# A change to a kernel

A Trainium2 kernel in raw Bass. Each change is traced through the code before it is run; then its result is given, and at the end why.

## The inputs

From the reference program:

~~~python
D_MODEL = 1024
BATCH = 1
SEQ = 256
DEPTH = 2
CHUNK = 64
Q_BLOCK = 128
N_A_LAYERS = DEPTH // 2
N_B_LAYERS = DEPTH - N_A_LAYERS
RWKV_HEAD = 64
RWKV_HEADS = D_MODEL // RWKV_HEAD
DECAY_LORA = 64
ICLR_LORA = 64
GATE_LORA = 160
LNX_EPS = 64e-5
MLA_HEADS = 16
QK_NOPE = 64
QK_ROPE = 32
V_HEAD = 64
Q_LORA = 384
KV_LORA = 256
ROPE_THETA = 10000.0
NEG_INF = -1e30
D_FF = 2816
CONV_W = 3
NORM_EPS = 1e-6
ROPE_THETA_2 = 500000.0
ROPE_FRACTION = 4
N_MIXERS = 2
DIFF_HEAD_DIM = 64
DIFF_HEADS = D_MODEL // (2 * DIFF_HEAD_DIM)
DIFF_V_DIM = 2 * DIFF_HEAD_DIM
DSA_HEAD_DIM = 64
DSA_HEADS = D_MODEL // DSA_HEAD_DIM
DSA_Q_RANK = D_MODEL // 4
IDX_HEADS = 8
IDX_DIM = 64
TOPK_MAX = 256
D_FF_2 = 4 * D_MODEL
N_DIFF_LAYERS = (DEPTH + 1) // 2
N_DSA_LAYERS = DEPTH // 2
_drawn_inputs = setup_inputs
def setup_inputs(seed=0):
    out = dict(first_inputs(seed))
    for name, value in second_inputs(seed + 1).items():
        if name != "x":
            out[name + "_2"] = value
    return out
def setup_inputs(seed=0):
    import zlib
    import numpy as np
    out = dict(_drawn_inputs(seed))
    spreads = {}
    factors = {'ffn_conv_b': 4.873,
     'a_w1': 6.473,
     'a_w2': 6.807,
     'norm_mix_2': 4.338,
     'norm_mlp_2': 3.507,
     'diff_q_norm_2': 8.0,
     'diff_k_norm_2': 8.0,
     'diff_lam_q1_2': 4.913,
     'diff_lam_k1_2': 8.0,
     'diff_subln_2': 5.899,
     'dsa_cq_norm_2': 7.153,
     'dsa_q_norm_2': 8.0,
     'dsa_k_norm_2': 8.0}
    for name, (base, spread) in spreads.items():
        noise = np.random.default_rng([zlib.crc32(name.encode()), seed]).standard_normal(out[name].shape)
        drawn = base * np.exp(spread * noise) if base else spread * noise
        out[name] = __import__('jax').numpy.asarray(drawn.astype(out[name].dtype))
    for name, factor in factors.items():
        out[name] = (out[name] * factor).astype(out[name].dtype)
    return out
~~~

## The kernel

This version passes the check below. Parts that the changes do not touch are left out, as marked.

~~~python
from contextlib import ExitStack
import math
import numpy as np
import concourse.bass as bass
from concourse import mybir
F32 = mybir.dt.float32
F32R = mybir.dt.float32r
I32 = mybir.dt.int32
ALU = mybir.AluOpType
ACT = mybir.ActivationFunctionType
AX_X = mybir.AxisListType.X
P = 128
T = 256
NT = T // P
D = 1024
KT = D // P
# ... lines 17 to 20 left out
LORA = 64
GLORA = 160
# ... lines 23 to 39 left out
COLS = [("g0_mix", 8), ("g0_ffn", 8), ("g1_mix", 8), ("g_kv", 8), ("g1_ffn", 8), ("n0_mix", 8),
# ... lines 41 to 45 left out
CONSTS = [("ident", 128), ("eps", 2), ("blk16", 128), ("sel", 30), ("unit16", 16), ("amask", 384),
# ... lines 47 to 56 left out
def program(nc, d, out_d):
    COL, NCOL = offsets(COLS)
# ... lines 59 to 61 left out
    with ctx:
# ... lines 63 to 70 left out
        def sem(name):
            return ctx.enter_context(nc.semaphore(name))
        ps = ctx.enter_context(nc.psum_tensor("ps", [P, 8, 512], F32))
# ... lines 74 to 78 left out
        cols = sb("cols", [P, NCOL])
# ... lines 80 to 95 left out
        hTh = over("hTh", "hT", 0, [P, KT, T])
        def col(name, k):
            return cols[:, COL[name][0] + k:COL[name][0] + k + 1]
        def gcol(name, k):
            return col(name, 0 if name == "sub" else k)
        def colx(name, k):
            return cols[:, bass.ds(COL[name][0] + k, 1)]
# ... lines 103 to 108 left out
        ident = cst("ident")
        def mask(name):
            return masks[:, MASKS.index(name), :].bitcast(I32)
        class Carve:
            def __init__(self, at=0):
                self.at = at
            def __call__(self, n):
                a = self.at
                self.at += n
                assert self.at <= NAR, self.at
                return arena[:, a:a + n]
        con_in = sem("con_in")
        early_in = sem("early_in")
        kp = {n: sem("kp_" + n) for n in ["wh", "wl", "xh", "xl"]}
        const_in = sem("const_in")
        rows_in = sem("rows_in")
        picks_in = sem("picks_in")
        x_in = sem("x_in")
        a_loaded = [sem("a_loaded0"), sem("a_loaded1")]
# ... lines 128 to 142 left out
        tp_rdy = sem("tp_rdy")
        hv_rdy = sem("hv_rdy")
        ha_rdy = sem("ha_rdy")
# ... lines 146 to 187 left out
        dn = {n: sem("dn_" + n) for n in
              ["hi", "lo",
               "h2", "l2",
# ... lines 191 to 195 left out
        def std(name, n0, n):
            v = kview(name, n)
            return [(0, 4, n, v[:, 0:4, n0:n0 + n]), (4 * n, 4, n, v[:, 4:8, n0:n0 + n])]
        A = []
        a_at = {}
# ... lines 201 to 256 left out
        def tbank(name, i):
            if name == "n0":
                return i
            return 4 + (i + {"n2": J["din"][0], "n3": J["sin"][0]}.get(name, 0)) % 4
        TI = {n: i for i, n in enumerate(["n0", "o0", "nf0", "n1", "o1", "nf1", "n2", "o2", "nm0",
# ... lines 262 to 420 left out
        a_kvd, a_qd, a_qu = a_at["kvd"] % 2, a_at["qd"] % 2, [(a_at["qu"] + s) % 2 for s in range(2)]
# ... lines 422 to 489 left out
        PE_N = {(u, name): n + 1 for n, (u, name) in enumerate(
            [(u, name) for u, name, _ in ORDER if name != "sx"])}
        EV_N = {}
        for e in "va":
            for n, (u, name, _) in enumerate([o for o in ORDER if o[2] == e]):
# ... lines 495 to 505 left out
        @block.sync
        def _(sp):
            xd = d["x"].rearrange("(t p) n -> p t n", p=P)
            sp.dma_start(x[:, 0, :], xd[:, 0, :]).then_inc(x_in, 16)
            sp.dma_start(con[:, 0:EARLY], d["con"][:, 0:EARLY]).then_inc(early_in, 16)
            sp.dma_start(x[:, 1, :], xd[:, 1, :]).then_inc(x_in, 16)
            sp.dma_start(con[:, EARLY:], d["con"][:, EARLY:]).then_inc(con_in, 16)
            sp.dma_start(cols[:, :], d["cols"]).then_inc(con_in, 16)
            def load_a(i):
                if i >= 2:
                    s, v = a_last[i - 2]
                    sp.wait_ge(s, v)
                for off, k, n, src in A[i]:
                    dst = ringA[:, i % 2, off:off + k * n].rearrange("p (k n) -> p k n", k=k)
                    sp.dma_start(dst, src).then_inc(a_loaded[i % 2], 16)
            def ffn_loads(w, gate_up):
                n = INST.index(w)
                a0, g0 = a_at[w], G0[w]
                def load_a(ch, par=None):
                    par = ch if par is None else par
                    ap = (a0 + par) % 2
                    if isinstance(ch, int):
                        s, v = a_last[a0 + ch - 2]
                        sp.wait_ge(s, v)
                    else:
                        sp.wait_ge(al_rdy, ch * 2 + (S0[w] - 2))
                    dst = ringA[:, ap, :].rearrange("p (k j n) -> p k j n", k=KT, j=2)
                    if gate_up:
                        wi = d["ffn_w_in%d" % n].rearrange("(k p) m -> p k m", p=P)
                        for j in range(2):
                            sp.dma_start(dst[:, :, j, :], wi[:, :, bass.ds(ch * 256 + j * DFF, 256)]
                                         ).then_inc(a_loaded[ap], 16)
                    else:
                        wi = d["mlp_w1_%d" % (n - 2)].rearrange("(k p) m -> p k m", p=P)
                        dst = ringA[:, ap, :].rearrange("p (k n) -> p k n", k=KT)
                        for j in range(2):
                            sp.dma_start(dst[:, 4 * j:4 * j + 4, :],
                                         wi[:, 4 * j:4 * j + 4, bass.ds(ch * 512, 512)]
                                         ).then_inc(a_loaded[ap], 16)
                def step(ch, par):
                    bp = (g0 + par) % 2
                    if isinstance(ch, int) and ch < 2:
                        if ch == 0:
                            load_a(0)
                            load_a(1)
                            sp.wait_ge(m_rdy, 2 * MI[w])
                    else:
                        load_a(ch, par)
                        sp.wait_ge(bl_rdy, ch * 2 + (2 * g0 - 2))
# ... lines 555 to 559 left out
                    for j in range(2):
                        src = wo[bass.ds((ch * 2 + j) * kk_ * P, kk_ * P), :].rearrange(
                            "(k p) m -> p k m", p=P)
                        sp.dma_start(dst[:, j], src).then_inc(b_loaded[bp], 16)
                    if w == "mlp0" and isinstance(ch, int) and ch == 1:
                        sp.dma_start(s_uq, kview("w_uqi", 1536)).then_inc(uq_in, 16)
                chunk_walk(sp, w, step)
            load_a(0)
            load_a(1)
            for dst, src in [(w2_sb, d["a_w2"]), (a2_sb, d["a_a2"]), (g2a_sb, d["a_g2"][0:P, :]),
# ... lines 570 to 574 left out
                sp.dma_start(dst, src).then_inc(const_in, 16)
            for i in range(2, a_at["ffn0"]):
                load_a(i)
                if i == a_at["w_r"] + 1:
                    sp.wait_ge(job_rdy, J["az"][0] + 4)
                    sp.dma_start(picks, d["picks"]).then_inc(picks_in, 16)
            sp.wait_ge(*EV_N[7, "sx"])
            sp.dma_start(rows[:, 0:4 * D], d["rows"][:, 0:4 * D].to_broadcast([P, 4 * D])
                         ).then_inc(rows_in, 16)
            ffn_loads("ffn0", True)
            load_a(a_at["kvd"])
            load_a(a_at["qd"])
            sp.wait_ge(m_rdy, 2 * (MI["ffn0"] + 1))
            v = kview("kv_w_up", 2048)
            for k in range(2):
                sp.dma_start(kvuf[:, k * 2048:(k + 1) * 2048], v[:, k, :]).then_inc(dn["kvu"], 16)
# ... lines 591 to 599 left out
            for t in range(NT):
                sp.wait_ge(x_done, x_at(7, t))
                sp.dma_start(out_d.rearrange("(t p) n -> p t n", p=P)[:, t, :], x[:, t, :]
                             ).then_inc(out_done, 16)
            sp.wait_ge(out_done, 32)
        @block.tensor
        def _(pe):
            mm = nc.tensor.matmul
            def wait_a(i):
                pe.wait_ge(a_loaded[i % 2], 32 * (i // 2 + 1))
            def turn16(name):
                if name in ("o1", "o3"):
                    pe.wait_ge(pre["ov"], {"o1": 16, "o3": 40}[name])
                for t in range(NT):
                    if name in XN:
                        pe.wait_ge(xn_rdy, 2 * XN[name] + t + 1)
                    for k in range(KT):
                        o = (k % 2) * T + t * P
                        dst = ps[:, tbank(name, k // 2), o:o + P]
                        if name in LATE:
                            if k == 0:
                                pe.wait_ge(x_done, x_at(NI[name] - 1, t, 1 - t))
                            elif t and k == KT // 2:
                                pe.wait_ge(x_done, x_at(NI[name] - 1, t))
                            last = nc.tensor.transpose(dst, x[:, t, k * P:(k + 1) * P], ident)
# ... lines 625 to 636 stand in the diff
            def wait_hT(name):
                pe.wait_ge(hv_rdy, 4 * (TI[name] + 1))
                pe.wait_ge(ha_rdy, 4 * (TI[name] + 1))
            def job_bank(j):
# ... lines 641 to 657 left out
            def split_slot(a, banks, name=None, done=None, between=None):
                n = A[a][0][2]
                for half in range(2):
                    ks = range(4 * half, 4 * half + 4)
                    pe.wait_ge(ah_rdy, 2 * SPLIT[a] + half + 1)
                    def product(t, left, right, start=False, stop=False, ready=None, ks=ks):
                        for k in ks:
                            if ready is not None and name and t == 0 and k % 2 == 0:
                                pe.wait_ge(ready, 4 * TI[name] + k // 2 + 1)
                            ins = mm(ps[:, banks[t], 0:n], left[:, k, t * P:(t + 1) * P],
                                     right[:, half, (k % 4) * n:(k % 4) * n + n],
                                     start=(start and k == 0), stop=(stop and k == KT - 1))
                        return ins
                    if done is m_rdy and half == 1:
                        pe.wait_ge(al_rdy, 2 * SPLIT[a] + half + 1)
                        for t in range(NT):
                            product(t, hTh, Ah)
                            product(t, hTl, Ah)
                            product(t, hTh, Al, stop=True).then_inc(m_rdy, 1)
                        continue
                    if name and half == 0:
                        for k in ks:
                            for t in range(NT):
                                product(t, hTh, Ah, start=True, ready=ha_rdy, ks=[k])
                        pe.wait_ge(al_rdy, 2 * SPLIT[a] + 1)
                        for t in range(NT):
                            product(t, hTh, Al)
                        for t in range(NT):
                            last = product(t, hTl, Ah, ready=hv_rdy)
                    else:
                        for t in range(NT):
                            product(t, hTh, Ah, start=True, ready=ha_rdy)
# ... lines 690 to 692 left out
                        for t in range(NT):
                            last = product(t, hTh, Al, stop=True)
                            if half == 1 and done is not None:
                                last.then_inc(done, 1)
                    if half == 0 or done is None:
                        last.then_inc(a_used, 1)
                    if half == 0 and between is not None:
# ... lines 700 to 710 left out
            def ffn(w, nf):
                n = INST.index(w)
                g0 = G0[w]
                def first_of_all():
                    pe.wait_ge(ah_rdy, S0[w] + 1)
                    pe.wait_ge(al_rdy, S0[w] + 1)
                    for k in range(KT):
                        if k % 2 == 0:
                            pe.wait_ge(ha_rdy, 4 * TI[n_in] + k // 2 + 1)
                        for part in (Ah, Al):
                            for j in range(2):
                                mm(ps[:, j, 0:T], part[:, 0, k * T + j * P:k * T + j * P + P],
# ... lines 723 to 829 left out
            def block_rows(ch):
                pe.wait_ge(picks_in, 16)
                pe.wait_ge(wk["nblk"], ch + 1)
                for b, widths in enumerate(COLUMNS):
                    for w in widths:
                        i = BLK - 1 - w
                        _b, o, _w = REP[i]
                        last = mm(ps[:, b, o - 512 * b:o - 512 * b + H * w],
                                  picks[:, i * P:(i + 1) * P], nblk[:, :, i + 1:BLK],
# ... lines 839 to 844 stand in the diff
            a = a_at["lora"]
            wait_a(a)
            wl = 2 * LORA + GLORA
            j = J["lora"][0]
            b = job_bank(j)
            for i in range(2):
                xi = fm(MIXES[i][1])
                for k in range(KT):
                    if k % 4 == 0:
                        pe.wait_ge(xs_rdy, 2 * i + k // 4 + 1)
                    o = k * wl + i * LORA
# ... lines 856 to 860 left out
            for q, (o0, n) in enumerate([(2 * LORA, P), (2 * LORA + P, GLORA - P)]):
                for k in range(KT):
                    if q == 0 and k % 4 == 0:
                        pe.wait_ge(xs_rdy, 5 + k // 4)
                    o = k * wl + o0
# ... lines 866 to 868 left out
            for s in range(4):
                b = job_bank(J["k"][0] + s)
                for q in range(2):
                    for i, (w, v) in enumerate(((kwh[:, s % 2, :], kxh), (kwh[:, s % 2, :], kxl),
                                                (kwl[s % 2][:, :], kxh))):
                        if q == 0:
                            pe.wait_ge(*((kp["wh"], s + 1), (kp["xl"], 1), (kp["wl"], s + 1))[i])
# ... lines 876 to 920 left out
            for m, src in enumerate((bT, k2)):
                for jj in range(2):
                    b = job_bank(j)
                    for q in range(4):
                        k = 4 * jj + q
                        last = nc.tensor.transpose(ps[:, b, q * P:(q + 1) * P],
                                                   fm(src)[:, k, 0:P], ident)
# ... lines 928 to 1028 left out
            keep(3, 3)
            out_proj(0)
            keep(7, 7)
            turn16("nf0")
            ffn("ffn0", 1)
            def small_turn(b0, src, kts, n):
                pe.wait_ge(pre["tsm"], n)
                for k in range(kts):
                    for t in range(NT):
                        o = (k % 2) * T + t * P
                        last = nc.tensor.transpose(ps[:, b0 + k // 2, o:o + P],
                                                   src[:, t, k * P:(k + 1) * P], ident)
                last.then_inc(dn["turn"], 1)
            def down(i, b0, w, hi, lo, hi_rdy, lo_rdy):
                n0 = 0 if i == 0 else 4 * TI["n1"]
# ... lines 1044 to 1050 stand in the diff
                        pe.wait_ge(dn["lo"], i + 1)
                    for t in range(NT):
                        for k in range(KT):
                            if rdy is not None and t == 0 and k % 2 == 0:
# ... lines 1055 to 1062 stand in the diff
                    if rdy is not None:
                        pe.wait_ge(rdy, n[0] if rdy is dn["tl"] else n[1])
                    for j in range(4):
                        if rdy is None:
                            job_bank(j0 + j)
                        t, o = j % 2, cols_[j // 2]
                        for k in range(len(wh)):
                            last = mm(ps[:, bank(j0 + j), 0:w], left[:, k, t * P:(t + 1) * P],
                                      right[k][:, o:o + w],
                                      start=(right is wh and left is hi and k == 0),
                                      stop=(right is wl and k == len(wh) - 1))
                        if right is wl:
                            last.then_inc(job_rdy, 1)
            def heads_turn(s0, n, src, h0):
                for s in range(s0, s0 + n):
                    if s >= 4:
                        pe.wait_ge(dn["kto"], s - 3)
                    for i in range(4):
                        h, t = h0 + 2 * (s - s0) + i // 2, i % 2
                        last = nc.tensor.transpose(ps[0:QD, s % 4, i * P:(i + 1) * P],
                                                   src[:, t, h, :], ident)
                    last.then_inc(dn["kt"], 1)
            def turn_blocks(j0, blocks):
                for jj in range((len(blocks) + 1) // 2):
                    b = job_bank(j0 + jj)
                    for i in range(2 * jj, min(2 * jj + 2, len(blocks))):
                        src, w = blocks[i]
                        for t in range(NT):
                            o = (i % 2) * T + t * P
                            last = nc.tensor.transpose(ps[0:w, b, o:o + P], src(t), ident)
                    last.then_inc(job_rdy, 1)
            def attend(layer, qt, kt, v, dv, softs, values=None):
                _, pr, pT = soft(softs)
# ... lines 1096 to 1106 left out
                def turn(h):
# ... lines 1108 to 1116 left out
                    for i in range(3):
                        last = nc.tensor.transpose(ps[:, b, i * P:(i + 1) * P],
                                                   pr[:, (per * h) % 4, i * P:(i + 1) * P], ident)
# ... lines 1120 to 1135 left out
                for h in range(heads):
                    if diff and h == heads - 2:
                        keep(3, 3)
# ... lines 1139 to 1146 left out
            keep(6, 7)
            turn16("n1")
            down(0, 0, KV_LORA + QK_ROPE, h2h, h2l, dn["h2"], dn["l2"])
            down(1, 2, Q_LORA, hTh, hTl, ha_rdy, hv_rdy)
            pe.wait_ge(dn["hi"], 4)
# ... lines 1152 to 1158 left out
            for s in range(2):
                pe.wait_ge(dn["hi"], 5 + s)
                wh, wl = [[w[:, k * 768:(k + 1) * 768] for k in range(3)]
# ... lines 1162 to 1304 left out
        def _(act):
            chain = [0]
            A_ = nc.scalar.activation
# ... lines 1308 to 1334 left out
            def late_norm(name):
                for t in range(NT):
                    act.wait_ge(x_done, x_at(NI[name] - 1, t))
                    ins = A_(xn[:, t, :], x[:, t, :], ACT.Square, accum_out=st[:, t:t + 1])
                    if LATE[name] == 0:
                        ins.then_inc(rms_rdy, 1)
                        act.wait_ge(rms_rdy, 2 * NI[name] + t + 1)
                if LATE[name]:
                    link(ins)
                    A_(st[:, 2:4], st[:, 0:2], ACT.Sqrt, bias=eps, scale=1.0 / D).then_inc(rms_rdy, 2)
            def scaled(dst, p, t):
                return A_(dst, p, ACT.Copy, scale=st[:, 4 + t:5 + t])
            def turned(name, gain, gain2=None):
                n = TI[name]
                for k in range(4, 8):
# ... lines 1350 to 1353 left out
                    if gain:
                        A_(hT[:, k, :], src, ACT.Copy, scale=col(gain, k)).then_inc(ha_rdy, 1)
                    else:
                        nc.scalar.copy(hT[:, k, :], src).then_inc(ha_rdy, 1)
# ... lines 1358 to 1375 left out
            def turned_split(name, gain=None):
                n = TI[name]
                for b in range(4):
                    act.wait_ge(tp_rdy, 4 * n + b + 1)
                    if gain is None:
                        last = nc.scalar.copy(hTh[:, 2 * b:2 * b + 2, :].rearrange("p k t -> p (k t)"),
                                              ps[:, tbank(name, b), :])
                    for k in (2 * b, 2 * b + 1) if gain else ():
                        last = A_(hTh[:, k, :], ps[:, tbank(name, b), (k % 2) * T:(k % 2) * T + T],
                                  ACT.Copy, scale=gcol(gain, k))
                    last.then_inc(ha_rdy, 1)
            def round_slot(a, half):
                act.wait_ge(a_loaded[a % 2], 32 * (a // 2 + 1))
# ... lines 1389 to 1393 left out
            def round_a(w, ch, par, half):
                a0, g0 = a_at[w], G0[w]
                ap = (a0 + par) % 2
                act.wait_ge(a_loaded[ap], ch * 16 + (32 * ((a0 + par) // 2 + 1) - 16 * par))
# ... lines 1398 to 1411 left out
            def ffn(w, gelu, then=None):
                g0 = G0[w]
                round_b(w, 0, 0, 0)
                def step(ch, par):
                    last = isinstance(ch, int) and ch == NCH[w] - 1
                    for half in range(2):
# ... lines 1418 to 1420 left out
                        if last and half and then is not None:
                            round_slot(a_at[then], 0)
                        if gelu:
                            act.wait_ge(gc_rdy, n)
                            A_(ge[:, half, :], gc[:, half, :], ACT.Gelu_apprx_tanh
                               ).then_inc(ge_rdy, 1)
                        else:
                            act.wait_ge(f1_rdy, n)
                            act.wait_ge(h_rdy, n + -2)
                            if isinstance(ch, int) and ch + half == 0:
                                A_(rl[:, 0, :].rearrange("p (j t) -> p j t", j=2), ps[:, 0:2, 0:T],
                                   ACT.Relu).then_inc(ge_rdy, 1)
                            else:
                                A_(rl[:, half, :], ps[:, 4 + half, :], ACT.Relu).then_inc(ge_rdy, 1)
# ... lines 1435 to 1444 left out
            def turned_queries(put, qz, gain, n):
                act.wait_ge(pre["gt"], 1)
                act.wait_ge(qz_rdy, n)
                for s in range(4):
                    put(s, *[lambda p, i=i: A_(
                        pairs(qz)[64 * i:64 * i + 64, 2 * s:2 * s + 2, i, :],
                        p[64 * i:64 * i + 64, :].rearrange("p (k t) -> p k t", k=2),
                        ACT.Copy, scale=gain[64 * i:64 * i + 64, :])
# ... lines 1453 to 1457 left out
            def feature_copies(j, dst, parts):
                for s in parts:
# ... lines 1460 to 1465 left out
            def k_round(s):
                a = a_at["w_k"] + s // 2
                act.wait_ge(a_loaded[a % 2], 32 * (a // 2 + 1))
                if s >= 2:
                    act.wait_ge(job_rdy, J["k"][0] + s - 1)
                nc.scalar.copy(by_k(kwh[:, s % 2, :]), k_unit(s)).then_inc(kp["wh"], 1)
            act.wait_ge(early_in, 16)
            prime(ACT.Sqrt)
            norm("n0")
            act.wait_ge(con_in, 32)
            turned("n0", "g0_mix")
            for s in range(2):
                k_round(s)
            j = J["lora"][0]
            job(j, lambda p: A_(lT[0:LORA, 0:T], p[0:LORA, 0:T], ACT.Tanh),
                lambda p: nc.scalar.copy(lT[0:LORA, T:2 * T], p[0:LORA, T:2 * T]))
            act.wait_ge(xs_rdy, 8)
            nc.scalar.copy(kxh[:, :, :], fm(MIXES[3][1])).then_inc(kp["xh"], 1)
            job(j + 1, lambda p: A_(sigg[:, 0:T], p[:, 0:T], ACT.Sigmoid),
                lambda p: A_(sigg[0:GLORA - P, T:2 * T], p[0:GLORA - P, T:2 * T], ACT.Sigmoid))
# ... lines 1486 to 1490 left out
            A_(cs2[:, :, :, :], cs2[:, :, :, :], ACT.Sin).then_inc(wk["cs"], 1)
            feature_copies(J["k"][0], kT_, [2, 3])
            j = J["wz"][0]
            for dst, bias in ((zs, "w0"), (aT, "a0")):
                for s in range(4):
                    job(j, *[lambda p, q=q: A_(fm(dst)[:, 2 * s + q, :], p[:, q * T:(q + 1) * T],
                                               ACT.Sigmoid, bias=col(bias, 2 * s + q))
# ... lines 1498 to 1501 left out
            A_(kinv[0:H, :], ps[0:H, 0, 0:T], ACT.Sqrt).then_inc(wk["kroot"], 1)
# ... lines 1503 to 1526 left out
            A_(eQ, zs, ACT.Exp).then_inc(wk["exp"], 1)
            act.wait_ge(wk["k2d"], 1)
            A_(eN, Lc, ACT.Exp, scale=-1.0).then_inc(wk["exp"], 1)
# ... lines 1530 to 1532 left out
            A_(AR[:, :, :, 1, :], Lc.rearrange("p (k c t) -> p k c t", c=2, t=P), ACT.Exp
               ).then_inc(wk["exp"], 1)
            A_(cl, cl, ACT.Exp).then_inc(wk["exp"], 1)
# ... lines 1536 to 1578 left out
            turned_split("o0")
# ... lines 1580 to 1585 left out
            turned_split("nf0", "g0_ffn")
            ffn_start("ffn0", 1)
            ffn("ffn0", True)
            prime(ACT.Sqrt)
            def round_m(i, rdy, n):
# ... lines 1591 to 1598 stand in the diff
                diff = layer == 1
                per = 2 if diff else 1
                u0, h0 = 16 * layer, [0, 16, 24][layer]
                def turned_p(h):
# ... lines 1603 to 1605 left out
                def squares(h):
                    act.wait_ge(pre["ov"], h0 + h + 1)
                    for t in range(NT):
                        o = (8 * t + h) * P
                        ins = A_(d_sq[:, o:o + P], xn[:, t, h * P:(h + 1) * P], ACT.Square,
                                 accum_out=st[:, 24 + 8 * t + h:25 + 8 * t + h])
                    return ins
                for u in range(16):
# ... lines 1614 to 1619 left out
                    A_(pr[:, i, 0:P], s_[:, (u0 + u) % 3, 0:P], ACT.Exp, bias=nm[:, 0:1],
                       scale=-1.0, accum_out=sm[:, 0:1])
                    A_(pr[:, i, P:384], s_[:, (u0 + u) % 3, P:384], ACT.Exp, bias=nm[:, 1:2],
                       scale=-1.0, accum_out=sm[:, 1:2]).then_inc(pre["e"], 1)
# ... lines 1624 to 1634 left out
                turned_p(16 // per - 1)
                prime(ACT.Sqrt)
                if diff:
                    for h in range(5, 7):
# ... lines 1639 to 1652 stand in the diff
                act.wait_ge(dn["pe"], t + 1)
                scaled(m_down[:, t, :], ps[:, t, 0:288], t).then_inc(dn["out"], 1)
            for k in range(2):
                round_m(2 + k, dn["kvu"], 32)
            root("ckv", st[:, 18:20], st[:, 16:18], KV_LORA, eps)
            def latent(n, b0, dst, gain, kts):
                act.wait_ge(dn["turn"], n)
                for k in range(kts):
                    last = A_(dst[:, k, :], ps[:, b0 + k // 2, (k % 2) * T:(k % 2) * T + T], ACT.Copy,
                              scale=col(gain, k))
# ... lines 1663 to 1667 left out
            round_m(4, a_loaded[a_qu[0]], 32 * (a_at["qu"] // 2 + 1))
            root("cq", st[:, 22:24], st[:, 20:22], Q_LORA, eps)
            j = J["kvu"][0]
            for q in range(4):
                if q == 2:
                    round_m(5, a_loaded[a_qu[1]], 32 * ((a_at["qu"] + 1) // 2 + 1))
# ... lines 1674 to 1695 left out
            turned_split("o1")
# ... lines 1697 to 1701 left out
            turned_split("nf1", "g1_ffn")
# ... lines 1703 to 1706 left out
            turned_split("n2", "n0_mix")
            round_slot(a_at["din"], 1)
            late_norm("n2")
# ... lines 1710 to 1715 left out
            for s in range(5):
# ... lines 1717 to 1722 left out
                elif s == 4:
                    act.wait_ge(pre["src2"], 1)
                    A_(d_lam[:, 2:4], d_lam[:, 0:2], ACT.Exp).then_inc(pre["osd"], 1)
# ... lines 1726 to 1730 left out
                if s == 3:
                    turned_queries(lambda i, *f: diff_turned(1 + i, i, *f), d_QZ, col("dqk", 0), 1)
# ... lines 1733 to 1736 left out
            A_(st[:, 40:56], st[:, 24:40], ACT.Sqrt, bias=eps, scale=0.5 / HD).then_inc(pre["osd"], 1)
            round_slot(a_at["wo2"], 0)
            turned_split("o2", "sub")
# ... lines 1740 to 1763 left out
            aside(1, 3, *[lambda p, k=k: A_(s_cqT[:, k, :], p[:, k * T:(k + 1) * T], ACT.Copy,
                                            scale=col("cq_n", k)) for k in range(2)])
# ... lines 1766 to 1782 left out
            for i in range(IDX_H):
# ... lines 1784 to 1786 left out
                A_(s_ixr[:, i % 2, :], ps[:, i % 3, 0:384], ACT.Relu).then_inc(pre["ixr"], 1)
            round_slot(sin + 3, 1)
            round_slot(sin + 4, 0)
            for t in range(NT):
                last = A_(s_sq[:, 2048 + t * 1024:3072 + t * 1024], s_k[:, t, :], ACT.Square)
            last.then_inc(pre["osq"], 1)
            turned_queries(lambda s, *f: aside(5 + s, s, *f), s_QZ, col("sqk", 0), 2)
# ... lines 1794 to 1799 left out
            turned_split("o3")
# ... lines 1801 to 1803 left out
            turned_split("nm1", "n1_mlp")
            ffn_start("mlp1", 1)
            late_norm("nm1")
            ffn("mlp1", False)
        @block.gpsimd
        def _(pool):
# ... lines 1810 to 1815 left out
            def head_gains():
# ... lines 1817 to 1820 left out
                for i, name in enumerate(("dqk", "sqk")):
                    link(G.tensor_tensor(col(name, 0), col(name, 0), col(name, 1), ALU.mult))
                a = CON["turned"][0]
                for name in ("dqk", "sqk"):
                    ins = G.tensor_scalar(col(name, 0), col(name, 0), con[:, a:a + 1],
# ... lines 1826 to 1839 left out
            for p0, p1 in ((32, 64), (64, P)):
                link(G.memset(sigg[p0:p1, T:2 * T], 0.0))
                last = G.memset(g2b_sb[p0:p1, :], 0.0)
                if p1 == P:
                    last.then_inc(pad_rdy, 1)
                else:
                    link(last)
            pool.wait_ge(pad_rdy, 1)
            link(G.memset(kinv, 0.0))
            pool.wait_ge(con_in, 32)
            G.tensor_copy(X.rearrange("p c h n -> p (c h) n"), bc(cst("unit16"), 1, 2 * H)
                          ).then_inc(wk["clean"], 1)
            pool.wait_ge(wk["clean"], 1)
            pool.wait_ge(wk["ops"], 1)
            G.memset(xn[:, 1, :], 0.0).then_inc(st_zero, 1)
            pool.wait_ge(st_zero, 1)
            pool.wait_ge(wk["cs"], 1)
            pool.wait_ge(con_in, 32)
            pool.wait_ge(const_in, 16 * 8)
            head_gains()
            for half in range(2):
                rest_slot(a_at["wo1"], half)
            pool.wait_ge(x_done, x_at(MI["ffn1"], 1))
            empty_halves(d_QZ, 1)
            pool.wait_ge(x_done, x_at(MI["mlp0"], 1))
# ... lines 1865 to 1872 left out
        def _(dve):
# ... lines 1874 to 1879 left out
            def late_scale(name):
                dve.wait_ge(rms_rdy, 2 * NI[name] + 2)
                if LATE[name]:
                    V.reciprocal(st[:, 4:6], st[:, 2:4]).then_inc(rs_rdy, 1)
                else:
                    link(V.tensor_scalar(st[:, 2:4], st[:, 0:2], 1.0 / D, EPS_NORM, ALU.mult, ALU.add))
                    link(V.reciprocal(st[:, 4:6], st[:, 2:4]))
            def norm(name, tiles=range(NT)):
                for t in () if name in LATE else tiles:
                    dve.wait_ge(rms_rdy, 2 * NI[name] + t + 1)
                    link(V.reciprocal(st[:, 4 + t:5 + t], st[:, 2 + t:3 + t]))
                    V.tensor_scalar(diag[:, t, :], ident, st[:, 4 + t:5 + t], None, ALU.mult
                                    ).then_inc(xn_rdy, 1)
            def turned(name, gain, gain2=None):
                n = TI[name]
                for k in range(4):
                    dve.wait_ge(tp_rdy, 4 * n + k // 2 + 1)
                    src = ps[:, tbank(name, k // 2), (k % 2) * T:(k % 2) * T + T]
                    if gain2:
                        V.tensor_scalar(hT2[:, k, :], src, col(gain2, k), None, ALU.mult)
                    if gain:
                        ins = V.tensor_scalar(hT[:, k, :], src, col(gain, k), None, ALU.mult)
# ... lines 1902 to 1931 left out
            def res_plain(mi, name=None):
                if name:
                    late_scale(name)
# ... lines 1935 to 1945 left out
            def turned_split(name, gain=None):
                n = TI[name]
                for b in range(4):
                    dve.wait_ge(ha_rdy, 4 * n + b + 1)
                    if gain is None:
                        last = V.tensor_tensor(
                            hTl[:, 2 * b:2 * b + 2, :].rearrange("p k t -> p (k t)"),
                            ps[:, tbank(name, b), :],
                            hTh[:, 2 * b:2 * b + 2, :].rearrange("p k t -> p (k t)").bitcast(F32),
                            ALU.subtract)
                    for k in (2 * b, 2 * b + 1) if gain else ():
                        last = V.scalar_tensor_tensor(
                            hTl[:, k, :], ps[:, tbank(name, b), (k % 2) * T:(k % 2) * T + T],
                            gcol(gain, k), hTh[:, k, :].bitcast(F32), ALU.mult, ALU.subtract)
                    last.then_inc(hv_rdy, 1)
# ... lines 1961 to 1976 left out
            def ffn(w, layer=None, then=None):
# ... lines 1978 to 1995 left out
                def step(ch, par):
                    last = isinstance(ch, int) and ch == NCH[w] - 1
                    for half in range(2):
                        if last and half and then is not None:
                            rest_slot(a_at[then], 0)
                        if layer is not None:
# ... lines 2002 to 2009 left out
                        if layer is None:
# ... lines 2011 to 2027 left out
                        if half == 0:
                            rest_b(w, ch, par, 1)
                        elif not last:
                            rest_b(w, ch + 1, 1 - par, 0)
                chunk_walk(dve, w, step)
            dve.wait_ge(early_in, 16)
            norm("n0")
            dve.wait_ge(con_in, 32)
            turned("n0", "g0_mix")
            dve.wait_ge(hv_rdy, 4)
            xf = fm(xx)
            def shifted(k0, k1):
                V.tensor_scalar(xf[:, k0:k1, 0:1], hT[:, k0:k1, 0:1], -1.0, None, ALU.mult)
                link(V.tensor_tensor(xf[:, k0:k1, 1:T], hT[:, k0:k1, 0:T - 1], hT[:, k0:k1, 1:T],
                                     ALU.subtract))
            def mix(n_, half):
                i, buf = MIXES[n_]
                for k in range(4 * half, 4 * half + 4):
                    last = V.scalar_tensor_tensor(fm(buf)[:, k, :], xf[:, k, :],
                                                  col("mu", 8 * i + k), hT[:, k, :],
                                                  ALU.mult, ALU.add)
                last.then_inc(xs_rdy, 1)
            def k_rest(s):
                dve.wait_ge(kp["wh"], s + 1)
                V.tensor_tensor(by_k(kwl[s % 2][:, :]), k_unit(s),
                                by_k(kwh[:, s % 2, :]).bitcast(F32), ALU.subtract
                                ).then_inc(kp["wl"], 1)
            shifted(0, 4)
            mix(0, 0)
            dve.wait_ge(ha_rdy, 4)
# ... lines 2058 to 2099 left out
            for s in range(4):
# ... lines 2101 to 2103 left out
                for k in (2 * s, 2 * s + 1):
                    ins = V.tensor_scalar(fm(kkb)[:, k, :], fm(kT_)[:, k, :], col("k_k", k), None,
# ... lines 2106 to 2308 left out
            def rest_m(i):
                dve.wait_ge(dn["hi"], i + 1)
                V.tensor_tensor(MW[i][2], MW[i][1], MW[i][0].bitcast(F32), ALU.subtract
                                ).then_inc(dn["lo"], 1)
            res_late(1, "g0_fres")
            rest_m(0)
            def attend(layer, dv, softs, scale, add):
                s_, pr, _ = soft(softs)
# ... lines 2317 to 2340 left out
                for u in range(16):
# ... lines 2342 to 2345 left out
                    for i, (lo, hi) in enumerate(((0, P), (P, 384))):
                        ins = V.tensor_tensor_reduce(
                            s1[:, lo:hi], ps[:, 2 + (u0 + u) % 4, lo:hi], add[:, lo:hi],
                            -scale if scale else st[:, 192 + 16 * i + u:193 + 16 * i + u],
# ... lines 2350 to 2374 left out
            def rms_tiles(name, src, n, at, dst, scale=None):
# ... lines 2376 to 2385 left out
            def rotate(x1, x2, turns, tmp, done=None):
# ... lines 2387 to 2393 left out
                if done is not None:
                    ins.then_inc(done, 1)
                else:
                    link(ins)
# ... lines 2398 to 2404 stand in the diff
                    last = V.scalar_tensor_tensor(
# ... lines 2406 to 2411 stand in the diff
            rms_tiles("ckv", m_down[:, :, 0:KV_LORA], KV_LORA, 16, m_ckvn).then_inc(pre["tsm"], 1)
            rest_m(2)
            def latent(n, b0, hi, lo, gain, kts):
                dve.wait_ge(dn["th"], n)
                for k in range(kts):
                    last = V.scalar_tensor_tensor(
                        lo[:, k, :], ps[:, b0 + k // 2, (k % 2) * T:(k % 2) * T + T], col(gain, k),
                        hi[:, k, :].bitcast(F32), ALU.mult, ALU.subtract)
# ... lines 2420 to 2452 left out
            turned_split("o1")
# ... lines 2454 to 2459 left out
            turned_split("nf1", "g1_ffn")
# ... lines 2461 to 2463 left out
            def heads(src, t=None):
                if t is None:
# ... lines 2466 to 2486 left out
            def rope2(src, h, tmp, gains=None, done=None):
                for t in range(NT):
                    s3 = src[:, t, :].rearrange("p (h n) -> p h n", h=h)
                    if gains is None:
# ... lines 2491 to 2496 left out
            turned_split("n2", "n0_mix")
# ... lines 2498 to 2643 left out
def kernel(**inputs):
# ... lines 2645 to 2649 left out
    parts = {"g0_mix": g["norm_g"][0, 0], "g0_ffn": g["norm_g"][0, 2], "g1_mix": g["norm_g"][1, 0],
# ... lines 2651 to 2656 left out
    for n, names in (("dqk", ("diff_q_norm_2", "diff_k_norm_2")),
                     ("sqk", ("dsa_q_norm_2", "dsa_k_norm_2"))):
        parts[n] = np.concatenate([np.tile(g[v].reshape(-1), 2) for v in names])
# ... lines 2660 to 2673 left out
        "cols": np.concatenate([tiles(parts[n]) for n, _ in COLS], axis=1),
# ... lines 2675 to 2699 left out
~~~

## The check

Each version is built for the chip and then run in the instruction-level simulator with its race detector on. The run must end, and the outputs must be finite and agree with the reference within bounds. A version can fail by a data race, a semaphore race, a deadlock, NaN or inf, wrong values, a read of memory that it has not written, or a refusal by the build. The simulator fills memory that was never written with NaN and refuses most reads of bytes that still belong to an earlier tile.

## Change 1, to the kernel above

~~~diff
--- before.py
+++ after.py
@@ -625,12 +625,18 @@
                         elif name in NI:
                             last = mm(dst, x[:, t, k * P:(k + 1) * P], diag[:, t, :],
                                       start=True, stop=True)
-                            if t == 0 and k == KT - 1 and name != "n0":
-                                keep(2, 0)
+                            if t == 0 and k == KT - 1:
+                                if name == "n0":
+                                    warm(6)
+                                else:
+                                    keep(2, 0)
                         else:
                             last = nc.tensor.transpose(dst, xn[:, t, k * P:(k + 1) * P], ident)
                         if t == 1 and k % 2:
                             last.then_inc(tp_rdy, 1)
+            def warm(n):
+                for _ in range(n):
+                    mm(ps[:, 7, 0:P], ident, ident, start=True, stop=True)
             def keep(n, b):
                 for _ in range(n):
                     mm(ps[:, b, 0:T], ident, con[:, 0:T], start=True, stop=True)
@@ -839,6 +845,7 @@
                                   start=True, stop=True)
                     last.then_inc(wk["nrep"], 1)
             pe.wait_ge(early_in, 16)
+            warm(6)
             turn16("n0")
             pe.wait_ge(con_in, 32)
             keep(10, 7)
@@ -1044,7 +1051,10 @@
                 wh = MW[i][0].rearrange("p (k n) -> p k n", k=KT)
                 wl = MW[i][2].rearrange("p (k n) -> p k n", k=KT)
                 pe.wait_ge(dn["hi"], i + 1)
-                for left, right, rdy in ((hi, wh, hi_rdy), (lo, wh, lo_rdy), (hi, wl, None)):
+                rest, low = (hi, wl, None), (lo, wh, lo_rdy)
+                parts = ((hi, wh, hi_rdy), rest, low) if i == 0 else ((hi, wh, hi_rdy), low, rest)
+                for part in parts:
+                    left, right, rdy = part
                     if rdy is None:
                         if i == 1:
                             small_turn(0, m_ckvn, 2, 1)
@@ -1055,8 +1065,8 @@
                                 pe.wait_ge(rdy, n0 + k // 2 + 1)
                             last = mm(ps[:, b0 + t, 0:w], left[:, k, t * P:(t + 1) * P], right[:, k, :],
                                       start=(right is wh and left is hi and k == 0),
-                                      stop=(rdy is None and k == KT - 1))
-                        if rdy is None:
+                                      stop=(part is parts[2] and k == KT - 1))
+                        if part is parts[2]:
                             last.then_inc(dn["pe"], 1)
             def up(j0, w, cols_, hi, lo, wh, wl, n):
                 for left, right, rdy in ((hi, wh, None), (lo, wh, dn["tl"]), (hi, wl, dn["lo"])):
@@ -1591,8 +1601,8 @@
                 act.wait_ge(rdy, n)
                 nc.scalar.copy(MW[i][0], MW[i][1]).then_inc(dn["hi"], 1)
             act.wait_ge(f1_rdy, 2 * (G0["ffn0"] + NCH["ffn0"]))
+            round_m(0, a_loaded[a_kvd], 32 * (a_at["kvd"] // 2 + 1))
             res_root(1)
-            round_m(0, a_loaded[a_kvd], 32 * (a_at["kvd"] // 2 + 1))
             round_m(1, a_loaded[a_qd], 32 * (a_at["qd"] // 2 + 1))
             def attend(layer, softs):
                 s_, pr, pT = soft(softs)
@@ -1639,14 +1649,13 @@
                         ins = squares(h)
                     link(ins)
                     act.wait_ge(pre["sq7"], 1)
-            late_norm("n1")
             for b in range(4):
                 act.wait_ge(tp_rdy, 4 * TI["n1"] + b + 1)
                 for k in (2 * b, 2 * b + 1):
                     last = A_(h2h[:, k, :], ps[:, tbank("n1", b), (k % 2) * T:(k % 2) * T + T],
                               ACT.Copy, scale=col("g_kv", k))
                 last.then_inc(dn["h2"], 1)
-            act.wait_ge(dn["l2"], 4)
+            late_norm("n1")
             turned_split("n1", "g1_mix")
             act.wait_ge(rs_rdy, LATE["n1"])
             for t in range(NT):
@@ -2398,7 +2407,6 @@
             def quarters(buf, h, n):
                 return [buf[:, i * h * n:(i + 1) * h * n].rearrange("p (h n) -> p h n", h=h)
                         for i in range(4)]
-            late_scale("n1")
             for b in range(4):
                 dve.wait_ge(dn["h2"], b + 1)
                 for k in (2 * b, 2 * b + 1):
@@ -2406,6 +2414,7 @@
                         h2l[:, k, :], ps[:, tbank("n1", b), (k % 2) * T:(k % 2) * T + T],
                         col("g_kv", k), h2h[:, k, :].bitcast(F32), ALU.mult, ALU.subtract)
                 last.then_inc(dn["l2"], 1)
+            late_scale("n1")
             turned_split("n1", "g1_mix")
             rest_m(1)
             dve.wait_ge(dn["out"], 2)
~~~

### Trace

1. The hunks in order.
   - `turn16`: for `n0`, after t=0 k=7, `warm(6)` runs where nothing ran before. It touches PSUM bank 7, `ident`.
   - A new `warm` runs after `early_in`, on bank 7.
   - `down`: for i=0 the order becomes hi·wh, hi·wl, lo·wh. `stop` and the `dn["pe"]` increment follow `parts[2]`. This touches banks 0 and 1, `dn["lo"]` and `dn["l2"]`.
   - ScalarE: `round_m(0, ...)` moves before `res_root(1)`. It touches `MW[0]`, `a_loaded` and `dn["hi"]`.
   - ScalarE: `late_norm("n1")` moves behind the `h2h` loop, and `act.wait_ge(dn["l2"], 4)` disappears. This touches `xn`, `st[:, 0:4]` and banks 4-7.
   - VectorE: `late_scale("n1")` moves behind the `h2l` loop. It touches `st[:, 4:6]`, `rms_rdy` and `rs_rdy`.

2. Does `warm` read something unwritten or overwrite a live bank? `pe.wait_ge(early_in, 16)` precedes the first call, and `ident` is the first of CONSTS; the passing `turn16("n0")` already needs it there in LATE mode or through `diag`. The output is 128 columns at bank 7. `tbank("n0", i)` returns `i`, so the transposed data is in banks 0-3. The first six products and the second six all come before `keep(10, 7)`, which writes the same bank. The moving and stationary operands are one SBUF view of the same dtype, which TensorE may read. Matmuls complete in program order. No reader of bank 7 can exist before any PE product was signalled from it. The closure names resolve because `warm` is defined before `turn16("n0")` is called.

3. Does `down(0)` still form a correct accumulation? For t=0 and t=1 the first part gives `start` at k=0 only: `right is wh and left is hi and k == 0`. The second part is `rest` = (hi, wl, None); it is not wh, so no start occurs, and `stop` is false. Before it, `pe.wait_ge(dn["lo"], 1)` covers wl. The third part is `low` = (lo, wh, `dn["l2"]`). At t=0 it waits at k=0,2,4,6 for n0 + 1..4 with n0=0, so 1,2,3,4. Start stays false because left is lo. `stop` comes at k=7, and the increment comes once per t, giving `dn["pe"]` 1 and 2. The same 48 products are summed, and banks 0 and 1 each hold one group. For i=1 the order is the old one, and `parts[2]` is the None part, so `small_turn(0, m_ckvn, 2, 1)` stays in place.

4. Can the earlier `round_m(0)` block? It waits for `a_loaded[a_kvd]`. SP issues that load after `ffn_loads("ffn0", True)`, subject to `a_last`, whose definition is left out. The preceding line `act.wait_ge(f1_rdy, 2 * (G0["ffn0"] + NCH["ffn0"]))` already stands behind the last first-half product of ffn0. `rest_m(0)` on VectorE waits `dn["hi"] >= 1`, and `dn["hi"]` still counts MW 0 first and MW 1 second. The address of `MW[0][0]` and the body of `res_root` are left out, so an alias with a buffer read by the last down-product cannot be judged. The retained `f1_rdy` wait is the printed guard.

5. Does moving the norm create a cycle? ScalarE now does h2h b=0..3 (each needs `tp_rdy`), then `late_norm`. VectorE waits `dn["h2"]` 1..4, increments `dn["l2"]` 1..4, then waits `rms_rdy >= 2*NI["n1"]+2`. ScalarE supplies that without waiting for VectorE's `dn["l2"]` or `late_scale`: its waits there are `x_done`, and its own chain. PE takes `tp_rdy` from transposes of `x`, independent of the scale. `act.wait_ge(rs_rdy, LATE["n1"])` still precedes `scaled(m_down...)`, so the reciprocal is ordered with its reader. There is no cycle. Whether `xn` shares bytes with `h2h` is in left-out allocations.

6. Which waits went away? Only `act.wait_ge(dn["l2"], 4)`. What did it order? The `h2l` loop on VectorE reads `ps[:, tbank("n1", b), ...]`, and `tbank("n1", b)` is 4+b because n1 is not in the shift dictionary: banks 4,5,6,7. `turned_split("n1", "g1_mix")` on ScalarE reads those same banks again: `A_(hTh[:, k, :], ps[:, tbank(name, b), ...])`, behind only `act.wait_ge(tp_rdy, 4 * n + b + 1)`, which the h2h loop already met.

7. Follow the two streams. ScalarE: h2h bank 4 → h2=1, bank 5 → 2, bank 6 → 3, bank 7 → 4. VectorE: h2l bank 4 once h2≥1, up to bank 7 once h2≥4. After h2=4, ScalarE runs `late_norm`: two Square passes over x, a link and a Sqrt. Then it reads bank 4, and at the last trip bank 7. Within the first trip of `turned_split`, `dve.wait_ge(ha_rdy, ...)` puts VectorE behind ScalarE for its own hTl reads, but this is the reverse direction. It says nothing about h2l reads being finished. Is there a path from `dn["l2"]` to ScalarE? PE waits `dn["l2"]` in `down(0)`, but ScalarE consumes `dn["pe"]` only after `turned_split`. `rs_rdy`, too, is waited for after it. So nothing orders the h2l read of bank 4+b with the hTh read of bank 4+b.

8. Does an unordered read-read matter? The Trainium skill's PSUM page states that ScalarE reading and VectorE reading one bank × quadrant at once raises `PSUM_COLLISION`, and that colliding readers mostly get wrong data. Both operands span all 128 partitions, so every quadrant is shared. In `turned` the engines take separate banks, and in `turned_split` VectorE follows by `ha_rdy`; the removed wait was the matching guard between the two passes.

9. Would timing hide it? Two squares over 1024 elements take about 2 µs on ScalarE. VectorE's remaining bank-7 work after h2=4 is two instructions of 256 elements, under 1 µs, plus any lag. An overlap is therefore unlikely on the usual schedule. A checker that follows semaphores still finds no order; one that needs actual overlap may find none.

10. Weighing: the warm-up products, the accumulation order and the semaphore counts close. The open finding is the two passes over banks 4-7 by ScalarE and VectorE with `dn["l2"]` no longer waited for. The forecast is an unordered PSUM bank access reported as a race, with real doubt because of the slack that `late_norm` gives.

Verdict before the run: it fails with a data race (chance of passing: 40 in 100).

### Result

The version failed with a data race.

~~~text
PsumBankConflict: PSUM bank conflict (core 0): Activation READ(ps) and the earlier DVE READ(ps) both use PSUM bank 4, partitions 0-31, and nothing orders them: the earlier instruction is DVE instruction #583 and engine Activation is only synchronized with DVE instructions through #580.
Prior Instruction I-10375 : DVE TensorScalarPtr out=[dt.float32r@h2l_79_set+256:[[2048, 128], [1, 256]]] in=[dt.float32@ps_set+2304:[[4096, 128], [1, 256]], dt.float32@cols_54_set+25:[[348, 128], [1, 1]], dt.float32@h2h_78_set+256:[[2048, 128], [1, 256]]] op0=AluOpType.mult reverse0=False op1=AluOpType.subtract reverse1=False apply_transpose=False is_tensor_scalar_addr=False is_scalar_tensor_tensor=True is_tensor_tensor_scan=False negate_second_output=False  update:S[dn_l2]++1
Current Instruction I-8034 : ACT Activation wait:S[tp_rdy]>=13 out=[dt.float32r@hTh_70_set:[[2048, 128], [1, 256]]] in=[dt.float32@ps_set+2048:[[4096, 128], [1, 256]], 0, dt.float32@cols_54_set+16:[[348, 128], [1, 1]], 0] func=ActivationFunctionType.Copy 
~~~

## Trying a fix

Step 6 found it: `act.wait_ge(dn["l2"], 4)` is gone. Activation's bank 4 read is b=0 of `turned_split("n1", "g1_mix")`, waiting only `tp_rdy` 13. DVE #583 is the `h2l` instruction for k=1 that increments `dn_l2`; Activation is synchronized only through #580.

~~~diff
--- before.py
+++ after.py
@@ -1657,4 +1657,5 @@
                 last.then_inc(dn["h2"], 1)
             late_norm("n1")
+            act.wait_ge(dn["l2"], 4)
             turned_split("n1", "g1_mix")
             act.wait_ge(rs_rdy, LATE["n1"])
~~~

The wait for 4 puts every `h2l` read of banks 4 to 7 before the first `hTh` read, and `late_norm("n1")` stays behind the `h2h` loop. VectorE reaches all four `dn["l2"]` increments after `dn["h2"]` alone, before `late_scale("n1")`, so no cycle arises. What remains is a hidden later fault: the new order in `down(0)` or an alias of `MW[0]` in left-out lines. A pass is likely. Chance of passing: 90 in 100.

The patched version passed the check.

The pass confirms that the missing order was the fault and that no further one shows in the simulator; the patched version was not run on a chip. The patch cures it by putting the deleted wait back behind `late_norm("n1")`; the rest of the change stays. Waiting for 4 before bank 4 is coarser than a wait for `b + 1` before each bank, so ScalarE may not start on bank 4 while VectorE still reads bank 7. No other printed place needs mending.

## Why change 1 failed

The deciding rule is the checker's, stated in its message, and the Trainium skill's PSUM page states it for the chip: ScalarE and VectorE reads of one bank × quadrant at once raise `PSUM_COLLISION` and mostly return wrong data. Before the change, the wait for `dn["l2"]` to reach 4 covered all four banks. A chip can be harmed when the reads overlap; how often `late_norm` hides it is not run.

The trace in hindsight. The forecast was right. Steps 6 and 7 decided it: the deleted wait was the only path from `dn["l2"]` to ScalarE's second pass, and step 8 supplied the read-read rule. Recounted: banks 4+b, `dn["l2"]` 1 to 4, 48 products in `down(0)`, and about 2.1 µs for the two Squares by the ScalarE formula. The result settles step 9's doubt: the checker objects to missing order, whatever slack the Squares give. Steps 4 and 5 left possible aliases of `MW[0][0]` and `xn` open on left-out lines. The patched version keeps the moved `round_m(0, ...)` and `late_norm("n1")`, the warm-ups and the new order in `down(0)`, so its pass speaks against a harmful alias of either, in the simulator only.

To carry over. When a change moves work and drops a semaphore wait between two passes over the same PSUM banks and partition quadrants, check whether another engine's accesses from the first pass are still ordered before the second, even where both only read; time spent in between is no order.
